# A change to a kernel

A Trainium2 kernel in raw Bass. Each change is traced through the code before it is run; then its result is given, and at the end why.

## The inputs

From the reference program:

~~~python
D_MODEL = 1024
BATCH = 1
SEQ = 1024
DEPTH = 2
CHUNK = 64
N_MEM = 256
Q_BLOCK = 128
RMS_EPS = 1e-6
S5_WIDTH = 512
S5_GROUP = 16
S5_GROUPS = S5_WIDTH // S5_GROUP
S5_STATE = 64
S5_DT_MIN = 1e-3
S5_DT_MAX = 1e-1
MLA_HEADS = 8
MLA_NOPE = 64
MLA_ROPE = 32
MLA_QK = MLA_NOPE + MLA_ROPE
MLA_V = 64
MLA_WIDTH = MLA_HEADS * MLA_V
MLA_Q_LORA = 256
MLA_KV_LORA = 128
ROPE_BASE = 10000.0
M2_INNER = 2 * D_MODEL
M2_HEADDIM = 64
M2_HEADS = M2_INNER // M2_HEADDIM
M2_GROUPS = 4
M2_STATE = 128
M2_CONV = 4
M2_CHUNK = 128
M2_CONV_DIM = M2_INNER + 2 * M2_GROUPS * M2_STATE
M2_DT_MIN = 1e-3
M2_DT_MAX = 1e-1
MEM_HEADS = 4
MEM_HD = 128
MEM_WIDTH = MEM_HEADS * MEM_HD
N_EVEN = (DEPTH + 1) // 2
N_ODD = DEPTH // 2
EVEN_SPLITS = (S5_WIDTH, S5_WIDTH, MLA_Q_LORA, MLA_KV_LORA, MLA_ROPE, MLA_WIDTH, MEM_WIDTH, MEM_WIDTH)
EVEN_IN = sum(EVEN_SPLITS)
EVEN_OUT = S5_WIDTH + MLA_WIDTH + MEM_WIDTH
ODD_SPLITS = (M2_INNER, M2_CONV_DIM, M2_HEADS, MEM_WIDTH, MEM_WIDTH)
~~~

The reference program's inputs, by name, type and shape:

~~~text
x: float32 [1, 1024, 1024]
mem: float32 [1, 256, 1024]
positions: int32 [1, 1024]
norm_g: float32 [2, 1024]
mem_norm_g: float32 [2, 1024]
mem_w_kv: float32 [2, 1024, 1024]
mem_q_norm_g: float32 [2, 128]
mem_k_norm_g: float32 [2, 128]
ev_w_in: float32 [1, 1024, 2976]
ev_w_out: float32 [1, 1536, 1024]
s5_a_re: float32 [1, 32, 64]
s5_a_im: float32 [1, 32, 64]
s5_log_dt: float32 [1, 32]
s5_b_re: float32 [1, 32, 64, 16]
s5_b_im: float32 [1, 32, 64, 16]
s5_c_re: float32 [1, 32, 16, 64]
s5_c_im: float32 [1, 32, 16, 64]
s5_d: float32 [1, 512]
s5_glu_w: float32 [1, 512, 512]
s5_glu_b: float32 [1, 512]
mla_q_a_norm_g: float32 [1, 256]
mla_w_uq: float32 [1, 256, 768]
mla_kv_a_norm_g: float32 [1, 128]
mla_w_ukv: float32 [1, 128, 1024]
mla_q_norm_g: float32 [1, 96]
mla_k_norm_g: float32 [1, 96]
od_w_in: float32 [1, 1024, 6176]
od_w_out: float32 [1, 2560, 1024]
m2_conv_w: float32 [1, 4, 3072]
m2_conv_b: float32 [1, 3072]
m2_dt_bias: float32 [1, 32]
m2_a_log: float32 [1, 32]
m2_d: float32 [1, 32]
m2_norm_g: float32 [1, 2048]
~~~

## The kernel

This version passes the check below. Parts that the changes do not touch are left out, as marked.

~~~python
import math
from contextlib import ExitStack
import concourse.bass as bass
import numpy as np
from concourse import mybir
F32 = mybir.dt.float32
F32R = mybir.dt.float32r
I32 = mybir.dt.int32
ALU = mybir.AluOpType
ACT = mybir.ActivationFunctionType
X = mybir.AxisListType.X
P = 128
D = 1024
S = 1024
TT = S // P
# ... lines 16 to 21 left out
SG, SC, SP_, L = 32, 16, 64, 8
NB = S // L
GQ = 8
NQ = SG // GQ
# ... lines 26 to 45 left out
]
class Plan:
    def __init__(self):
        self.n = 0
        self.base = {}
        self.units = []
        self.unit_last = {}
        self.gate_last = {}
        self.att = {}
        for layer in range(2):
            self.jobs(("mT", layer), MT)
            for i, name in enumerate(KV_UNITS):
                self.unit((layer, name), 1)
                for t in (2 * i, 2 * i + 1):
                    self.jobs(("xT", layer, t), 1)
            if layer:
                self.unit((1, "dt"), 1)
            for half in range(2):
                self.unit((layer, f"q{half}"), 2)
                if not half:
                    self.jobs(("kT", layer), 1)
                if layer and not half:
                    self.jobs(("dtT",), 1)
                self.unit((layer, f"zm{half}"), 2)
                self.jobs(("qss", layer, half), 1)
                self.attention(("mem", layer, half))
                if layer and not half:
                    self.jobs(("cs",), 1)
                self.unit((layer, f"om{half}"), TT)
            if layer == 0:
                self.unit((0, "u0"), 2)
                self.unit((0, "u1"), 2)
                for q in range(NQ):
                    self.jobs(("s5", q), 5)
                    self.unit((0, S5_UNITS[q]), 2)
                    self.jobs(("s5y", q), 1)
                self.unit((0, "zb0"), 2)
                self.jobs(("krT",), 1)
# ... lines 84 to 95 stand in the diff
            else:
                self.unit((1, "bc0"), 2)
                for g in range(GRP):
                    for key in (("x", 0), ("x", 1), ("cT", 0), ("x", 2), ("cT", 1), ("x", 3), ("cT", 2),
                                ("cT", 3), ("cT", 4)):
                        self.jobs((key[0], g, key[1]), 1)
                    for n in range(2):
                        self.unit_of_jobs((1, f"xs{g}{n}"), self.base["x", g, 2 * n + 1])
                    for n in range(2):
                        self.unit_of_gates((1, f"z{g}{n}"), 8 * g + 4 * n + 3)
                    self.jobs(("R", g, 0), 1)
                    self.jobs(("CB0", g), 1)
                    for c in range(TT):
                        self.jobs(("Y", g, c), 1)
                        if c < TT - 1:
                            self.jobs(("R", g, c + 1), 1)
                        self.jobs(("SC", g, c), 1)
                    if g < GRP - 1:
                        self.unit((1, f"bc{g + 1}"), 2)
                    for half in range(2):
                        self.jobs(("yT", g, half), TT // 2)
                        self.unit((1, f"oc{g}{half}"), TT)
    def jobs(self, key, count):
        self.base[key] = self.n
        self.n += count
    def unit(self, key, count):
        self.base[key] = self.n
        self.n += count
        self.unit_last[len(self.units)] = self.n - 1
        self.units.append(key)
    def qkv(self, p, t):
        return self.att["mla", p - 1, "QKV", t] if p else self.base["qkv", 0] + t
    def qkt(self, p, n):
        return self.att["mla", p - 1, "QKT", n] if p else self.base["qkT", 0] + n
    def unit_of_jobs(self, key, last):
        self.unit_last[len(self.units)] = last
        self.units.append(key)
    def unit_of_gates(self, key, last):
# ... lines 134 to 169 left out
def build(nc, a, out):
    plan = Plan()
    J = plan.base
    UNIT = {key: n for n, key in enumerate(plan.units)}
    with ExitStack() as ctx:
        arena_base = (nc.sbuf_base + 31) // 32 * 32
        def at(name, offset, shape, dt=F32):
            return nc.alloc_sbuf_tensor_at(name, [P] + list(shape), dt, offset=arena_base + offset)
        KB = 1024
        XTh = at("XTh", 0, [KD, S], F32R)
        XTl = at("XTl", 32 * KB, [KD, S], F32R)
        Wh = [at(f"Wh{i}", (64 + 16 * i) * KB, [UE], F32R) for i in range(2)]
        Wl = [at(f"Wl{i}", (72 + 16 * i) * KB, [UE], F32R) for i in range(2)]
        RAW = at("RAW", 96 * KB, [UE])
        H = at("H", 104 * KB, [TT, D])
        SCR = 136 * KB
        CON = 200 * KB
        def scr(name, kb, shape, dt=F32):
            return at(name, SCR + int(kb * KB), shape, dt)
# ... lines 189 to 219 left out
        Pre = small_at("Pre", [L + 1, SG])
        Pim = small_at("Pim", [L + 1, SG])
# ... lines 222 to 245 left out
        QSQ = scr("QSQ", 8, [2, S])
        ZM = scr("ZM", 16, [TT, UC])
        YTMh = scr("YTMh", 24, [2, S], F32R)
        YTMl = scr("YTMl", 32, [2, S], F32R)
        PM = [scr(f"PM{i}", 40 + i, [NM]) for i in range(2)]
        PTM = [scr(f"PTM{i}", 42 + i, [MT, P]) for i in range(2)]
        YM = [scr(f"YM{i}", 44 + i, [2 * AD]) for i in range(2)]
        UT = scr("UT", 0, [NQ, L, NB])
        U = scr("U", 16, [GQ, NB])
        TM = scr("TM", 20, [GQ, P])
        VA = scr("VA", 24, [GQ, P])
        VB = scr("VB", 28, [GQ, P])
        YB = scr("YB", 24, [GQ, NB])
        RR = scr("RR", 28, [GQ, NB])
        EA = scr("EA", 32, [GQ, P])
        EB = scr("EB", 36, [GQ, P])
        CO = scr("CO", 40, [GQ, NB])
        SI = scr("SI", 44, [GQ, NB])
        G = scr("G", 48, [GQ, 2 * L - 1, SC])
        CAX = scr("CAX", 44, [GQ * (P + SC)])
        CAF = CAX[:, 0:GQ * P].rearrange("p (g m) -> p g m", g=GQ)
        CAD = CAX[:, :].rearrange("p (g x) -> p g x", g=GQ)
        TG = scr("TG", 20, [2 * L - 1, SC])
        R1 = scr("R1", 48, [GQ, NB])
        R2 = scr("R2", 52, [GQ, NB])
        X1 = scr("X1", 56, [SG, SC])
        X2 = scr("X2", 58, [SG, SC])
        CA = scr("CA", 60, [SG, SC])
        CB = scr("CB", 62, [SG, SC])
        B1 = scr("B1", 16, [SG, SC])
        B2 = scr("B2", 18, [SG, SC])
        s5s = {n: scr(f"s5_{n}", 20 + 0.125 * i, [SG]) for i, n in enumerate(
            ("ar", "ai", "dt", "ard", "ang", "mag", "sin", "cos", "den", "nre", "t1", "t2", "fre", "fim",
             "t3", "t4"))}
        XT4 = scr("XT4", 22, [SG, SC])
        GW_ = scr("GW_", 48, [4, 512])
        ZA = at("ZA", 104 * KB, [NQ, L, NB])
        CQH = at("CQH", 120 * KB, [2, S])
# ... lines 284 to 292 stand in the diff
        KRO = small_at("KRO", [TT, ROPE], offset=layer_small)
# ... lines 294 to 300 stand in the diff
        ANG = scr("ANG", 58, [TT, HR])
        ANG2 = scr("ANG2", 58.5, [TT, HR])
        ANG3 = scr("ANG3", 59, [TT, HR])
        POS = scr("POS", 59.5, [TT], I32)
        POSF = scr("POSF", 59.5 + 0.03125, [TT])
        INV = scr("INV", 59.5625, [HR])
        krss = scr("krss", 59.75, [TT])
        lss = scr("lss", 60, [2, TT])
        rsq = scr("rsq", 60.125, [TT])
        rskv = scr("rskv", 60.25, [TT])
        GQB = scr("GQB", 60.5, [QK])
        GKB = scr("GKB", 61, [QK])
        YL = [scr(f"YL{i}", 62 + 0.5 * i, [P]) for i in range(2)]
        QR = at("QR", 0 * KB, [TT, 2, QK])
        KN = at("KN", 6 * KB, [TT, 2, NOPE])
        VL = [at("VL0", 10 * KB, [TT, 2, VD]), scr("VL1", 12, [TT, 2, VD])]
        SQ = at("SQ", 14 * KB, [TT, 2, QK])
        KF = at("KF", 20 * KB, [TT, 2, QK])
        RT = at("RT", 26 * KB, [TT, 2, HR])
        RT2 = at("RT2", 27 * KB, [TT, 2, HR])
        QT = at("QT", 28 * KB, [2, S])
        KT = at("KT", 36 * KB, [2, S])
        PL = [at(f"PL{i}", (44 + 4 * i) * KB, [S]) for i in range(2)]
        PTL = [at(f"PTL{i}", (52 + 4 * i) * KB, [TT, P]) for i in range(2)]
        QKS = scr("QKS", 61.5, [2, TT * 2])
        KRT = scr("KRT", 44, [S])
        YBh = scr("YBh", 44, [S], F32R)
        YBl = scr("YBl", 48, [S], F32R)
        YBh2 = at("YBh2", 60 * KB, [S], F32R)
        YBl2 = scr("YBl2", 52, [S], F32R)
        YTBh = [YBh, YBh2]
        YTBl = [YBl, YBl2]
        XR = [scr(f"XR{i}", 4.125 * i, [CONV - 1 + S]) for i in range(2)]
        XC = [scr("XC0", 8.25, [S]), scr("XC1", 44, [S])]
        ZC = scr("ZC", 0, [TT, GW])
        XM = scr("XM", 16, [TT, GW])
        BT = scr("BT", 32, [S])
        CT = scr("CT", 36, [S])
# ... lines 339 to 406 left out
        ya_ready, ya_hi = sem("ya_ready"), sem("ya_hi")
# ... lines 408 to 410 left out
        wq_ready = sem("wq_ready")
# ... lines 412 to 424 left out
        def drained(j):
            return slot_free[j % NSLOT], j // NSLOT + 1
# ... lines 427 to 441 left out
        pe_sees, act_sees, pool_sees, dve_sees, sp_sees = (Sees() for _ in range(5))
        att_index = {}
        for key in plan.att:
# ... lines 445 to 451 left out
        def _(pe):
# ... lines 453 to 455 left out
            def unit_begin(key):
                pe.wait_ge(w_lo, pe_sees(w_lo))
# ... lines 458 to 488 left out
            def unit_out(key, yts):
                w, j = unit_begin(key)
                wv = [x[:, :].rearrange("p (k n) -> p k n", k=2) for x in w]
                for t in range(TT):
                    acquire(j + t)
                    for half in range(2):
                        for k in range(2):
                            for c, (p, q) in enumerate(TRI3):
                                ins = pe.matmul(slot(j + t)[:, half * 512:half * 512 + 512],
                                                yts[k][p][:, t * P:t * P + P],
                                                wv[q][:, k, half * 512:half * 512 + 512],
                                                start=(k == 0 and c == 0), stop=(k == 1 and c == 2))
                    ins.then_inc(filled(j + t), 1)
# ... lines 502 to 507 left out
            def attention(key, qt, kt, v, p_sb, pt_sb, y_sb, nk, kdim, vd):
                A = att_index[key]
                for step in range(2 * TT + 5):
                    for what, i in attention_steps(step, key):
# ... lines 512 to 535 left out
                        elif what == "QKV":
                            qkv_product(key[1] + 1, i)
                        elif what == "QKT":
                            qkt_turn(key[1] + 1, i)
                        else:
                            pe.wait_ge(yn_ready, pe_sees(yn_ready))
                            transposes(plan.att[key + ("TR", i)],
                                       [y_sb[i % 2][:, f * P:f * P + P] for f in range(2 * vd // P)])
            def qkv_product(p, t):
                j = plan.qkv(p, t)
                acquire(j)
                for k in range(2):
                    pe.matmul(slot(j)[:, 0:2 * QK], CQ[:, k, t * P:t * P + P],
                              WUQ[:, k, p * 2 * QK:(p + 1) * 2 * QK], start=(k == 0), stop=(k == 1))
                ins = pe.matmul(slot(j)[:, 512:768], CKV[:, t * P:t * P + P],
                                WUKV[:, p * 256:(p + 1) * 256], start=True, stop=True)
                ins.then_inc(filled(j), 1)
            def qkt_turn(p, n):
                if n == 0:
                    pe.wait_ge(qk_final, pe_sees(qk_final))
# ... lines 556 to 573 left out
            def mem_part(layer):
                for t in range(MT):
                    pe.wait_ge(xs_ready, pe_sees(xs_ready))
                    transposes(J["mT", layer] + t, [XS[t % 2][:, k * P:k * P + P] for k in range(KD)])
                pe.wait_ge(*drained(J["mT", layer] + MT - 1))
                for i, name in enumerate(KV_UNITS):
                    unit_token((layer, name), tiles=MT, xt=(MTh, MTl), per=MT)
                    for t in (2 * i, 2 * i + 1):
                        pe.wait_ge(xs_ready, pe_sees(xs_ready))
# ... lines 583 to 587 left out
                for half in range(2):
                    unit_feature((layer, f"q{half}"))
                    if not half:
                        pe.wait_ge(km_ready, pe_sees(km_ready))
# ... lines 592 to 599 left out
                    pe.wait_ge(qsq_ready, pe_sees(qsq_ready))
# ... lines 601 to 612 left out
                    if layer and not half:
                        j = J["cs",]
                        pe.wait_ge(dt_ready, pe_sees(dt_ready))
# ... lines 616 to 621 left out
                    unit_out((layer, f"om{half}"), [(YTMh[:, f, :], YTMl[:, f, :]) for f in range(2)])
            pe.wait_ge(consts_in, pe_sees(consts_in, 16))
# ... lines 624 to 626 left out
            for q in range(NQ):
                j = J["s5", q]
                pe.wait_ge(g_ready, pe_sees(g_ready))
                acquire(j)
                for g in range(GQ):
                    ins = pe.transpose(slot(j)[:, g * P:g * P + P],
                                       G[:, g, 0:L, :].rearrange("p s c -> p (s c)"), ident)
                ins.then_inc(filled(j), 1)
                acquire(j + 1)
                for g in range(GQ):
                    ins = pe.matmul(slot(j + 1)[:, 0:(2 * L - 1) * SC], CAF[:, g, :],
# ... lines 638 to 640 left out
                transposes(j + 2, [TG[:, L - 1 - t:2 * L - 1 - t, :].rearrange("p s c -> p (s c)") for t in range(L)])
                pe.wait_ge(*drained(j))
                pe.wait_ge(u_in, pe_sees(u_in, 16 * L))
# ... lines 644 to 653 left out
                else:
                    unit_feature((0, S5_UNITS[q]))
                pe.wait_ge(rin_ready, pe_sees(rin_ready))
                pe.wait_ge(*drained(j + 2))
                jy = J["s5y", q]
                acquire(jy)
                for g in range(GQ):
                    o = slot(jy)[:, g * P:g * P + P]
                    pe.matmul(o, TM[:, g, :], U[:, g, :], start=True, stop=False)
                    pe.matmul(o[:, 1:NB], EA[:, g, :], R1[:, g, 0:NB - 1], start=False, stop=False)
                    ins = pe.matmul(o[:, 1:NB], EB[:, g, :], R2[:, g, 0:NB - 1], start=False, stop=True)
                ins.then_inc(filled(jy), 1)
            unit_token((0, "zb0"))
            pe.wait_ge(krt_ready, pe_sees(krt_ready))
            narrow_turn(J["krT",], KRT, ROPE)
            unit_token((0, "zb1"))
            for _ in range(NQ):
                pe.wait_ge(gelu_done, pe_sees(gelu_done))
            pe.wait_ge(glu_in, pe_sees(glu_in, 16))
            for i in range(NQ):
                j = J["glu",] + i
                acquire(j)
                for c in range(2):
                    for k in range(NQ):
                        ins = pe.matmul(slot(j)[:, c * 512:c * 512 + 512], GW_[:, k, i * P:i * P + P],
                                        UT[:, k, 4 * c:4 * c + 4, :].rearrange("p s k -> p (s k)"),
                                        start=(k == 0), stop=(k == NQ - 1))
                ins.then_inc(filled(j), 1)
            j = J["lss",]
            acquire(j)
            pe.wait_ge(lsq_ready, pe_sees(lsq_ready))
            for t in range(TT):
                for k in range(2):
                    pe.matmul(slot(j)[:, t:t + 1], SQL[:, k, t * P:t * P + P], small["ones"],
                              start=(k == 0), stop=(k == 1))
                ins = pe.matmul(slot(j)[:, TT + t:TT + t + 1], SQL[:, 2, t * P:t * P + P], small["ones"],
                                start=True, stop=True)
            ins.then_inc(filled(j), 1)
# ... lines 692 to 701 stand in the diff
                for n in range(1, 4):
                    pe.wait_ge(*drained(plan.qkt(p, n)))
                attention(("mla", p), lambda h: QT[:, h, :], lambda h: KT[:, h, :],
                          lambda b, h: VL[p % 2][:, b, h, :], PL, PTL, YL, lambda t: t + 1, QK, VD)
                if p % 2:
                    pe.wait_ge(*drained(plan.att["mla", p, "TR", TT - 1]))
                    unit_out((0, f"ob{p // 2}"), [(YTBh[f][:, :], YTBl[f][:, :]) for f in range(2)])
            mem_part(1)
            unit_feature((1, "bc0"))
            def x_job(g, f):
                j = J["x", g, f]
                acquire(j)
                for half in range(2):
                    for k in range(KD):
                        for c, (p, q) in enumerate(TRI3):
                            ins = pe.matmul(slot(j)[:, half * 512:half * 512 + 512],
                                            wv[p][:, k, (f % 2) * P:(f % 2) * P + P],
                                            (XTh, XTl)[q][:, k, half * 512:half * 512 + 512],
                                            start=(k == 0 and c == 0), stop=(k == KD - 1 and c == 2))
                ins.then_inc(filled(j), 1)
            def turn(g, i):
                pe.wait_ge(xc_ready, xc_seen(g, i))
                src = BT if i == 0 else XC[(i - 1) % 2]
                transposes(J["cT", g, i], [src[:, t * P:t * P + P] for t in range(TT)])
            def xc_seen(g, i):
                return 6 * g + (1 if i == 0 else i + 2)
            def z_tile(g, n):
                unit, t = n // TT, n % TT
                m = 8 * g + n // 2
                if n % TT == 0:
                    pe.wait_ge(w_lo, pe_sees(w_lo))
                if n % 2 == 0 and m >= 2:
                    pe.wait_ge(z_free[m % 2], m // 2)
                w = UNIT[1, f"z{g}{unit}"] % 2
                o = PS[:, NSLOT, (m % 2) * 512 + (n % 2) * UC:(m % 2) * 512 + (n % 2 + 1) * UC]
                wz = [x[w][:, :].rearrange("p (k n) -> p k n", k=KD) for x in (Wh, Wl)]
                for k in range(KD):
                    for c, (p, q) in enumerate(TRI3):
# ... lines 740 to 753 left out
            for g in range(GRP):
                pe.wait_ge(w_lo, pe_sees(w_lo))
# ... lines 756 to 760 left out
                pe.wait_ge(w_lo, pe_sees(w_lo))
# ... lines 762 to 778 left out
                for c in range(TT):
                    j = J["Y", g, c]
                    acquire(j)
                    if c == 0:
                        pe.wait_ge(hs_ready, pe_sees(hs_ready))
# ... lines 784 to 788 left out
                    pe.wait_ge(xd_ready, pe_sees(xd_ready))
                    pe.wait_ge(m_ready, pe_sees(m_ready))
# ... lines 791 to 796 left out
                    pe.wait_ge(xw_ready, pe_sees(xw_ready))
# ... lines 798 to 806 left out
                for half in range(2):
                    for tp in range(TT // 2):
                        if half == 0:
                            pe.wait_ge(yc_ready, pe_sees(yc_ready, 2))
# ... lines 811 to 814 left out
                    unit_out((1, f"oc{g}{half}"), [(YCh[:, f, :], YCl[:, f, :]) for f in range(2)])
        @block.scalar
        def _(act):
            def f(o, i, func, **kw):
                return act.activation(o, i, func, **kw)
# ... lines 820 to 847 left out
            def qkv_out(p, t):
                j = plan.qkv(p, t)
# ... lines 850 to 951 left out
            f(mag8[:, :], s5s["ard"][:, :], ACT.Exp, scale=float(L)).then_inc(s5_exp, 1)
            trig(s5s["t1"][:, :], s5s["t2"][:, :], s5s["sin"][:, :], s5s["cos"][:, :])
            for n in range(2):
                key = (0, f"u{n}")
                begin(key)
                for i in range(2):
                    act.wait_ge(*full(J[key] + i))
                    f(UT[:, 2 * n + i, :, :].rearrange("p s k -> p k s"),
                           slot(J[key] + i).rearrange("p (k s) -> p k s", s=L), ACT.Copy).then_inc(emptied(J[key] + i), 1)
            for q in range(NQ):
                j = J["s5", q]
                act.wait_ge(*full(j))
                if q:
                    act.wait_ge(ym_out, act_sees(ym_out, 16 * L))
# ... lines 966 to 970 left out
                f(TG[:, :, :].rearrange("p s c -> p (s c)"), slot(j + 1)[:, 0:(2 * L - 1) * SC], ACT.Copy
                  ).then_inc(emptied(j + 1), 1)
                act.wait_ge(*full(j + 2))
                f(TM[:, :, :].rearrange("p g (t c) -> p t g c", c=SC),
                  slot(j + 2).rearrange("p (t g c) -> p t g c", t=L, g=GQ), ACT.Copy).then_inc(emptied(j + 2), 1)
# ... lines 976 to 980 left out
                for i in range(2):
                    ju = J[key] + i
                    act.wait_ge(*full(ju))
                    if q < 2:
                        f(ZA[:, 2 * q + i, :, :].rearrange("p s k -> p k s"),
                          slot(ju).rearrange("p (k s) -> p k s", s=L), ACT.Silu).then_inc(emptied(ju), 1)
                    elif q == 2:
                        f(CQH[:, i, :], slot(ju), ACT.Copy).then_inc(emptied(ju), 1)
                    elif i == 0:
                        f(CKVH[:, :], slot(ju), ACT.Copy).then_inc(emptied(ju), 1)
                    if q and i == 0:
                        act.wait_ge(pre_gelu, act_sees(pre_gelu))
                        f(UT[:, q - 1, :, :], UT[:, q - 1, :, :], ACT.Gelu_apprx_tanh).then_inc(gelu_done, 1)
                    if q == 3 and i == 1:
                        f(KRTH[0:ROPE, :], slot(ju)[0:ROPE, :], ACT.Copy).then_inc(emptied(ju), 1)
                jy = J["s5y", q]
                act.wait_ge(*full(jy))
                f(YB[:, :, :].rearrange("p g m -> p (g m)"), slot(jy), ACT.Copy).then_inc(emptied(jy), 1)
            act.wait_ge(*drained(J[0, "ckv"] + 1))
            f(KRT[0:ROPE, :], KRTH[0:ROPE, :], ACT.Copy).then_inc(krt_ready, 1)
            f(CQ[:, :, :], CQH[:, :, :], ACT.Copy)
            f(CKV[:, :], CKVH[:, :], ACT.Copy).then_inc(cq_ready, 1)
            begin((0, "zb0"))
            act.wait_ge(pre_gelu, act_sees(pre_gelu))
            f(UT[:, NQ - 1, :, :], UT[:, NQ - 1, :, :], ACT.Gelu_apprx_tanh).then_inc(gelu_done, 1)
            act.wait_ge(ym_out, act_sees(ym_out, 16 * L))
            for half in range(2):
                key = (0, f"zb{half}")
                if half:
                    begin(key)
                for i in range(2):
                    act.wait_ge(*full(J[key] + i))
                    f(ZB[:, 4 * i:4 * i + 4, half * UC:half * UC + UC],
                      slot(J[key] + i).rearrange("p (t n) -> p t n", t=4), ACT.Silu).then_inc(emptied(J[key] + i), 1)
                if half == 0:
                    j = J["krT",]
                    act.wait_ge(*full(j))
                    f(KR[:, :, :].rearrange("p t n -> p (t n)"), slot(j)[:, 0:TT * ROPE], ACT.Copy
                      ).then_inc(emptied(j), 1)
                    trig(ANG[:, :, :], ANG3[:, :, :], sinT[:, :, :], cosT[:, :, :])
            begin((0, "oa0"))
            def glu_sigmoid(i):
                j = J["glu",] + i
                act.wait_ge(*full(j))
# ... lines 1025 to 1031 stand in the diff
                glu_sigmoid(i)
                glu_hi(i - 1)
            glu_hi(NQ - 1)
            act.wait_ge(*drained(J["lss",]))
            f(lss[:, :, :], lss[:, :, :], ACT.Sqrt).then_inc(root_ready, 1)
            act.wait_ge(rs_ready, act_sees(rs_ready))
            begin((0, "oa1"))
            for t in range(TT):
                qkv_out(0, t)
            root(QKS[:, :, :])
            for n in range(2):
                qt_out(0, n)
            for p in range(4):
                attention(("mla", p), PL, lambda t: t + 1,
                          lambda t: YTBh[p % 2][:, t * P:t * P + P].unsqueeze(1), 1, PTL)
                if p % 2:
                    begin((0, f"ob{p // 2}"))
            mem_part(1)
            def raw(g, n):
                if n in (0, 2, 4):
                    begin((1, f"bc{g}" if n == 0 else f"xs{g}{n // 2 - 1}"))
                j = J[1, f"bc{g}"] + n if n < 2 else J["x", g, n - 2]
                act.wait_ge(*full(j))
                f(XR[n % 2][:, CONV - 1:], slot(j), ACT.Copy).then_inc(emptied(j), 1)
            def z_out(g, m):
                act.wait_ge(z_full[m % 2], (8 * g + m) // 2 + 1)
                half, t = m // 4, 2 * (m % 4)
                f(ZC[:, t:t + 2, half * UC:half * UC + UC],
                  PS[:, NSLOT, (m % 2) * 512:(m % 2) * 512 + 512].rearrange("p (t n) -> p t n", t=2),
                  ACT.Copy).then_inc(z_free[m % 2], 1)
            raw(0, 0)
            raw(0, 1)
            for g in range(GRP):
                for n in range(6):
                    act.wait_ge(conv_done, act_sees(conv_done))
                    dst = (BT, CT, XC[n % 2])[min(n, 2)]
                    f(dst[:, :], dst[:, :], ACT.Silu).then_inc(xc_ready, 1)
                    if n + 2 < 6:
# ... lines 1070 to 1105 left out
        def _(pool):
            def tt(o, x, y, op=ALU.mult):
                return pool.tensor_tensor(o, x, y, op)
# ... lines 1109 to 1111 left out
            def rotate(x1, x2, c, s, t1, t2):
                step(tt(t1, x1, s))
# ... lines 1114 to 1116 left out
                step(tt(x1, x1, t2, ALU.subtract))
                tt(x2, x2, t1, ALU.add)
            def normed_heads(p):
                pool.wait_ge(*drained(plan.qkv(p, TT - 1)))
# ... lines 1121 to 1140 left out
            def split(n):
                pool.wait_ge(w_hi, pool_sees(w_hi))
                e = UE if unit_cols(plan.units[n]) is None else KD * unit_cols(plan.units[n])
                tt(Wl[n % 2][:, 0:e], RAW[:, 0:e], Wh[n % 2][:, 0:e].bitcast(F32), ALU.subtract).then_inc(w_lo, 1)
# ... lines 1145 to 1151 left out
            for layer in range(2):
# ... lines 1153 to 1160 left out
                if layer == 0:
# ... lines 1162 to 1167 left out
                    for k in range(2):
                        tt(SQL[:, k, :], CQ[:, k, :], CQ[:, k, :])
                    tt(SQL[:, 2, :], CKV[:, :], CKV[:, :]).then_inc(lsq_ready, 1)
                    splits((0, "oa0"))
# ... lines 1172 to 1174 left out
                    pool.tensor_scalar(WUKV[:, :], WUKV[:, :], small["kvag"], None, ALU.mult).then_inc(wq_ready, 1)
                    splits((0, "oa1"))
# ... lines 1177 to 1186 left out
                    if c:
                        pool.wait_ge(*drained(J["SC", g, c - 1]))
                    elif g == 0:
                        pool.wait_ge(dt_done, pool_sees(dt_done))
                    if c or g:
                        pool.wait_ge(t2_used, pool_sees(t2_used))
                    hs = slice(g * HG, g * HG + HG)
                    xv = XM[:, c, :].rearrange("p (h n) -> p h n", h=HG)
                    for o, m, fl in ((XD, dtv[:, c, hs], xd_ready), (XW, wst[:, c, hs], xw_ready),
                                     (T2, dskip[:, hs], t2_ready)):
                        tt(o[:, :].rearrange("p (h n) -> p h n", h=HG), xv,
                                   m.unsqueeze(2).to_broadcast([P, HG, HD])).then_inc(fl, 1)
                    if c == 5:
                        splits((1, f"z{g}1"))
                splits((1, f"oc{g}1"))
        @block.vector
        def _(dve):
            def step(ins):
                ins.then_inc(dve_step, 1)
                dve.wait_ge(dve_step, dve_sees(dve_step))
            def tt(o, x, y, op=ALU.mult):
                return dve.tensor_tensor(o, x, y, op)
            def ts(o, x, s1, op0, s2=None, op1=None):
                return dve.tensor_scalar(o, x, s1, s2, op0, op1) if op1 is not None else \
                    dve.tensor_scalar(o, x, s1, None, op0)
            def lo(j, dst, hi_part, src):
                dve.wait_ge(hi_ready, dve_sees(hi_ready))
                tt(dst, src, hi_part.bitcast(F32), ALU.subtract).then_inc(emptied(j), 1)
            def rroot(x, ss, n):
                ts(x, ss, 1.0 / n, ALU.mult, EPS, ALU.add).then_inc(mean_ready, 1)
                dve.wait_ge(root_ready, dve_sees(root_ready))
                step(dve.reciprocal(x, x))
            def normed(src, t, rs, gain, before):
                if before is not None:
                    dve.wait_ge(*full(before))
                dve.scalar_tensor_tensor(XS[t % 2][:, :], src[:, t, :], rs[:, t:t + 1], gain[:, :],
                                         ALU.mult, ALU.mult).then_inc(xs_ready, 1)
# ... lines 1224 to 1231 stand in the diff
            def head_scales(p):
                dve.wait_ge(qsq2_ready, dve_sees(qsq2_ready))
                step(dve.reduce_sum(QKS[:, 0, :].rearrange("p (t h) -> p t h", h=2), SQ[:, :, :, :], X))
                kss = QKS[:, 1, :].rearrange("p (t h) -> p t h", h=2)
                step(dve.reduce_sum(kss, KF[:, :, :, 0:NOPE], X))
                step(tt(kss, kss, krss[:, :].unsqueeze(2).to_broadcast([P, TT, 2]), ALU.add))
                rroot(QKS[:, :, :], QKS[:, :, :], QK)
                dve.memset(trash[:, 2:3], 0.0).then_inc(qks_ready, 1)
            def kt_out(p, n):
                j = plan.qkt(p, n)
                dve.wait_ge(*full(j))
                c0 = 512 * (n - 2)
                dve.tensor_copy(KT[0:QK, :, c0:c0 + 512].rearrange("p h (t x) -> p t h x", x=P),
                                slot(j)[0:QK, :].rearrange("p (t h x) -> p t h x", t=4, h=2)).then_inc(emptied(j), 1)
            def attention(key, pt_sb, y_sb, z, nk, lo_dst, hi_dst, nf, vd, causal):
                A = att_index[key]
                for st in range(2 * TT + 5):
                    if st == NORM_STEP and key[0] == "mla" and key[1] < 3:
                        head_scales(key[1] + 1)
                    for what, i in attention_steps(st, key):
                        if what == "S":
                            j = plan.att[key + ("S", i)]
                            n = nk(i // 2) * P
                            dve.wait_ge(*full(j))
                            if causal:
                                step(dve.memset(slot(j)[0:64, n - 64:n], -1e30))
                            if i >= 4:
                                dve.wait_ge(*drained(plan.att[key + ("S", i - 4)]))
                            step(dve.reduce_max(nmax[:, i % 4:i % 4 + 1], slot(j)[:, 0:n], X))
                            tt(nbias[:, i % 4:i % 4 + 1], nmax[:, i % 4:i % 4 + 1],
                                               nsc_q[:, i // 2, i % 2:i % 2 + 1]).then_inc(bias_ready, 1)
                        elif what == "PT" and not scalar_turns(key, i):
                            j = plan.att[key + ("PT", i)]
                            n = nk(i // 2) * P
                            dve.wait_ge(*full(j))
                            dve.tensor_copy(pt_sb[i % 2][:, 0:nk(i // 2), :].rearrange("p b n -> p (b n)"),
                                                 slot(j)[:, 0:n]).then_inc(emptied(j), 1)
                        elif what == "PV" and i % 2:
                            t = i // 2
                            dve.wait_ge(*drained(plan.att[key + ("S", i)]))
# ... lines 1272 to 1287 left out
            def step_sizes():
# ... lines 1289 to 1300 left out
                step(ts(DTB[:, :, :], DTB[:, :, :], 1.0, ALU.subtract))
# ... lines 1302 to 1310 left out
            def decays():
# ... lines 1312 to 1317 left out
                tt(c2[2], c2[1], c2[0], ALU.subtract).then_inc(cs_ready, 1)
                dve.wait_ge(decay_ready, dve_sees(decay_ready))
                tt(wst[:, :, :], DTC[:, :, :], dtv[:, :, :]).then_inc(dt_done, 1)
            def mem_part(layer):
# ... lines 1322 to 1351 left out
                for half in range(2):
# ... lines 1353 to 1367 left out
                    add_h((layer, f"om{half}"))
            def reduce_angle(x, turns, c):
                step(ts(turns, x, 1.0 / TWO_PI, ALU.mult, MAGIC, ALU.add))
                step(ts(turns, turns, MAGIC, ALU.subtract))
# ... lines 1372 to 1387 left out
            dve.tensor_copy(z["t1"], z["ang"]).then_inc(ang_ready, 1)
            step(ts(th8[:, :], z["ang"], float(L), ALU.mult))
# ... lines 1390 to 1396 left out
            for n in range(2, L + 1):
                step(tt(z["t1"], Pim[:, n - 1, :], Pim[:, 1, :]))
                step(tt(Pre[:, n, :], Pre[:, n - 1, :], Pre[:, 1, :]))
                step(tt(Pre[:, n, :], Pre[:, n, :], z["t1"], ALU.subtract))
                step(tt(z["t1"], Pre[:, n - 1, :], Pim[:, 1, :]))
                step(tt(Pim[:, n, :], Pim[:, n - 1, :], Pre[:, 1, :]))
                step(tt(Pim[:, n, :], Pim[:, n, :], z["t1"], ALU.add))
            step(tt(z["den"], z["ar"], z["ar"]))
            step(tt(z["t1"], z["ai"], z["ai"]))
            step(tt(z["den"], z["den"], z["t1"], ALU.add))
            step(dve.reciprocal(z["den"], z["den"]))
            step(ts(z["nre"], Pre[:, 1, :], 1.0, ALU.subtract))
            step(tt(z["t1"], z["nre"], z["ar"]))
            step(tt(z["t2"], Pim[:, 1, :], z["ai"]))
            step(tt(z["t1"], z["t1"], z["t2"], ALU.add))
            step(tt(z["fre"], z["t1"], z["den"]))
            step(tt(z["t1"], Pim[:, 1, :], z["ar"]))
            step(tt(z["t2"], z["nre"], z["ai"]))
            step(tt(z["t1"], z["t1"], z["t2"], ALU.subtract))
            step(tt(z["fim"], z["t1"], z["den"]))
# ... lines 1417 to 1424 left out
            tt(X2[:, :, :], X2[:, :, :], XT4[:, :, :], ALU.subtract).then_inc(u_ready, 1)
            dve.wait_ge(u_ready, dve_sees(u_ready))
            four = [P, GQ, L, SC]
# ... lines 1428 to 1432 left out
            for q in range(NQ):
# ... lines 1434 to 1437 left out
                pre, pim = (v[:, L - 1::-1, gs].rearrange("p n g -> p g n").unsqueeze(3).to_broadcast(four)
# ... lines 1439 to 1444 left out
                step(dve.memset(G[:, :, L:, :], 0.0))
                step(tt(G[:, :, 0:L, :], pre, x1))
                tt(G[:, :, 0:L, :], G[:, :, 0:L, :], co, ALU.add).then_inc(g_ready, 1)
# ... lines 1448 to 1453 left out
                step(tt(ea, ea, eb, ALU.subtract))
# ... lines 1455 to 1466 left out
                dve.wait_ge(*full(j + 3))
                v = slot(j + 3).rearrange("p (g m) -> p g m", g=GQ)
                tt(R1[:, :, :], CO[:, :, :], v).then_inc(emptied(j + 3), 1)
                dve.wait_ge(*full(j + 4))
                v = slot(j + 4).rearrange("p (g m) -> p g m", g=GQ)
                tt(R2[:, :, :], SI[:, :, :], v).then_inc(emptied(j + 4), 1)
                dve.wait_ge(*drained(j + 4))
                step(tt(R1[:, :, :], R1[:, :, :], R2[:, :, :], ALU.add))
                for g in range(GQ):
                    ins = dve.tensor_tensor_scan(RR[:, g, :], mag8[:, q * GQ + g:q * GQ + g + 1].to_broadcast([P, NB]),
                                                 R1[:, g, :], 0.0, ALU.mult, ALU.add)
                step(ins)
                step(tt(R1[:, :, :], CO[:, :, :], RR[:, :, :]))
                tt(R2[:, :, :], SI[:, :, :], RR[:, :, :]).then_inc(rin_ready, 1)
                dve.wait_ge(rin_ready, dve_sees(rin_ready))
            def rotate(x1, x2, c, s, t1, t2):
                step(tt(t1, x1, s))
                step(tt(t2, x2, s))
                step(tt(x1, x1, c))
                step(tt(x2, x2, c))
                step(tt(x1, x1, t2, ALU.subtract))
                step(tt(x2, x2, t1, ALU.add))
            skip_term(NQ - 1)
            dve.wait_ge(rope_in, dve_sees(rope_in, 64))
            step(dve.tensor_copy(POSF[:, :], POS[:, :]))
            step(tt(ANG[:, :, :], POSF[:, :].unsqueeze(2).to_broadcast([P, TT, HR]),
                    INV[:, :].unsqueeze(1).to_broadcast([P, TT, HR])))
            reduce_angle(ANG[:, :, :], ANG2[:, :, :], ANG3[:, :, :])
            dve.memset(trash[:, 1:2], 0.0).then_inc(ang_ready, 1)
            dve.wait_ge(trig_ready, dve_sees(trig_ready))
            dve.wait_ge(kr_sq, dve_sees(kr_sq))
            step(dve.reduce_sum(krss[:, :], KRS[:, :, :], X))
            step(tt(KRO[:, :, :], KR[:, :, :], GKB[:, NOPE:QK].unsqueeze(1).to_broadcast([P, TT, ROPE])))
            rotate(KRO[:, :, 0:HR], KRO[:, :, HR:ROPE], cosT[:, :, :], sinT[:, :, :], ANG[:, :, :], ANG2[:, :, :])
            def glu_product(i):
                dve.wait_ge(*drained(J["glu",] + i))
                step(tt(YP[:, i, :], YP[:, i, :], UT[:, i, :, :].rearrange("p s k -> p (s k)")))
# ... lines 1504 to 1512 stand in the diff
            for i in range(1, NQ):
                glu_product(i)
                glu_lo(i - 1)
            glu_lo(NQ - 1)
            j = J["lss",]
            dve.wait_ge(*full(j))
            ts(lss[:, 0, :], slot(j)[:, 0:TT], 1.0 / QL, ALU.mult, EPS, ALU.add)
            ts(lss[:, 1, :], slot(j)[:, TT:2 * TT], 1.0 / KL_, ALU.mult, EPS, ALU.add).then_inc(emptied(j), 1)
            dve.wait_ge(root_ready, dve_sees(root_ready))
# ... lines 1522 to 1530 stand in the diff
                scales(QKS[:, 0, :].rearrange("p (t h) -> p t h", h=2), QK ** -0.5)
                attention(("mla", p), PTL, YL, lambda t: ZB[:, t, p * P:p * P + P], lambda t: t + 1,
                          lambda t: YTBl[p % 2][:, t * P:t * P + P].unsqueeze(1),
                          lambda t: YTBh[p % 2][:, t * P:t * P + P].unsqueeze(1), 1, VD, True)
                if p % 2:
                    add_h((0, f"ob{p // 2}"))
            mem_part(1)
            for x in XR:
                step(dve.memset(x[:, 0:CONV - 1], 0.0))
            for g in range(GRP):
                def turned(i):
                    j = J["cT", g, i]
                    dve.wait_ge(*full(j))
                    dst = BM[:, :, :] if i == 0 else XM[:, :, (i - 1) * P:i * P]
                    dve.tensor_copy(dst, slot(j).rearrange("p (t n) -> p t n", t=TT)).then_inc(emptied(j), 1)
                for n in range(6):
                    tile = (16 + g, 20 + g, 4 * g, 4 * g + 1, 4 * g + 2, 4 * g + 3)[n]
                    dst = (BT, CT, XC[n % 2])[min(n, 2)]
                    x = XR[n % 2]
                    dve.wait_ge(*drained(J[1, f"bc{g}"] + n if n < 2 else J["x", g, n - 2]))
                    if n > 3:
                        turned(n - 3)
                    w = small["convw"][:, CONV * tile:CONV * tile + CONV]
                    step(ts(dst[:, :], x[:, 0:S], w[:, 0:1], ALU.mult, small["convb"][:, tile:tile + 1], ALU.add))
                    for k in range(1, CONV):
                        ins = dve.scalar_tensor_tensor(dst[:, :], x[:, k:k + S], w[:, k:k + 1], dst[:, :],
                                                       ALU.mult, ALU.add)
                        if k < CONV - 1:
                            step(ins)
                    ins.then_inc(conv_done, 1)
                    if n == 3:
                        turned(0)
                dve.memset(HS[:, :], 0.0).then_inc(hs_ready, 1)
                dve.wait_ge(hs_ready, dve_sees(hs_ready))
                turned(3)
                turned(4)
                hs = slice(g * HG, g * HG + HG)
# ... lines 1568 to 1571 left out
                def differences(c):
# ... lines 1573 to 1577 left out
                    tt(MD[:, :, :], MD[:, :, :], csb, ALU.subtract).then_inc(diff_ready, 1)
# ... lines 1579 to 1620 left out
                for half in range(2):
# ... lines 1622 to 1626 left out
                    add_h((1, f"oc{g}{half}"))
        @block.sync
        def _(sp):
# ... lines 1630 to 1670 left out
            for i in range(NQ):
                sp.wait_ge(*drained(J[0, f"u{i // 2}"] + i % 2))
                sp.dma_start(a["u_bounce"][i], UT[:, i, :, :].rearrange("p s k -> p (s k)")).then_inc(u_out, 16)
            sp.wait_ge(u_out, sp_sees(u_out, 16 * NQ))
            sp.wait_ge(u_ready, sp_sees(u_ready))
            def load_u(q):
                ub = a["u_bounce"][q].rearrange("(g c) (s k) -> s c g k", c=SC, s=L)
                for s in range(L):
                    sp.dma_start(U[s * SC:s * SC + SC, :, :], ub[s]).then_inc(u_in, 16)
            load_u(0)
            for q in range(NQ):
                yb = a["y_bounce"][q].rearrange("(g c) (s k) -> s c g k", c=SC, s=L)
                loads(UNIT[0, S5_UNITS[q]] + 1)
                sp.wait_ge(*drained(J["s5y", q]))
                for s in range(L):
                    sp.dma_start(yb[s], YB[s * SC:s * SC + SC, :, :]).then_inc(ym_out, 16)
                if q < NQ - 1:
# ... lines 1688 to 1690 left out
                sp.wait_ge(ym_out, sp_sees(ym_out, 16 * L))
# ... lines 1692 to 1700 left out
            for _ in range(NQ):
                sp.wait_ge(pre_gelu, sp_sees(pre_gelu))
            for t in range(NQ, TT):
                sp.dma_start(H[:, t, :], a["h_bounce"][t * P:t * P + P, :]).then_inc(h_in, 16)
            loads(UNIT[0, "oa1"])
            for t in range(NQ):
# ... lines 1707 to 1731 left out
def unit_source(key, a):
# ... lines 1733 to 1735 left out
    at = EV if layer == 0 else OD
# ... lines 1737 to 1749 left out
    if name[:2] == "oa":
# ... lines 1751 to 1769 left out
def kernel(**inputs):
# ... lines 1771 to 1810 left out
    aps["u_bounce"] = nc.dram_tensor("u_bounce", [NQ, P, S], F32, kind="Internal").ap()
    aps["h_bounce"] = nc.dram_tensor("h_bounce", [S, D], F32, kind="Internal").ap()
    aps["y_bounce"] = nc.dram_tensor("y_bounce", [NQ, P, S], F32, kind="Internal").ap()
# ... lines 1814 to 1817 left out
~~~

## The check

Each version is built for the chip and then run in the instruction-level simulator with its race detector on. The run must end, and the outputs must be finite and agree with the reference within bounds. A version can fail by a data race, a semaphore race, a deadlock, NaN or inf, wrong values, a read of memory that it has not written, or a refusal by the build. The simulator fills memory that was never written with NaN and refuses most reads of bytes that still belong to an earlier tile.

## Change 1, to the kernel above

~~~diff
--- before.py
+++ after.py
@@ -84,12 +84,11 @@
                 self.unit((0, "zb1"), 2)
                 self.jobs(("glu",), NQ)
                 self.jobs(("lss",), 1)
-                for half in range(2):
-                    self.unit((0, f"oa{half}"), TT)
+                self.unit((0, "oa0"), TT)
+                self.jobs(("qkv", 0), TT)
+                self.unit((0, "oa1"), TT)
+                self.jobs(("qkT", 0), 4)
                 for p in range(4):
-                    if p == 0:
-                        self.jobs(("qkv", 0), TT)
-                        self.jobs(("qkT", 0), 4)
                     self.attention(("mla", p))
                     if p % 2:
                         self.unit((0, f"ob{p // 2}"), TT)
@@ -284,9 +283,9 @@
         CKVH = at("CKVH", 128 * KB, [S])
         KRTH = at("KRTH", 132 * KB, [S])
         YIN = at("YIN", 132 * KB, [S])
-        YAh = at("YAh", 0, [NQ, S], F32R)
-        YAl = at("YAl", 16 * KB, [NQ, S], F32R)
-        YP = at("YP", 32 * KB, [NQ, S])
+        YP = at("YP", 12 * KB, [NQ, S])
+        YAh = [at(f"YAh{i}", (28 + 16 * i) * KB, [2, S], F32R) for i in range(2)]
+        YAl = [at(f"YAl{i}", (36 + 16 * i) * KB, [2, S], F32R) for i in range(2)]
         CQ = scr("CQ", 16, [2, S])
         CKV = scr("CKV", 40, [S])
         KR = scr("KR", 63, [TT, ROPE])
@@ -294,7 +293,7 @@
         WUQ = scr("WUQ", 0, [2, MH * QK])
         WUKV = scr("WUKV", 6, [MH * (NOPE + VD)])
         ZB = scr("ZB", 24, [TT, 512])
-        SQL = at("SQL", 48 * KB, [3, S])
+        SQL = at("SQL", 0, [3, S])
         KRS = scr("KRS", 56, [TT, ROPE])
         cosT = scr("cosT", 57, [TT, HR])
         sinT = scr("sinT", 57.5, [TT, HR])
@@ -692,10 +691,11 @@
             for half in range(2):
                 for _ in range(2):
                     pe.wait_ge(ya_ready, pe_sees(ya_ready))
-                unit_out((0, f"oa{half}"), [(YAh[:, 2 * half + f, :], YAl[:, 2 * half + f, :]) for f in range(2)])
-            pe.wait_ge(wq_ready, pe_sees(wq_ready))
-            for t in range(TT):
-                qkv_product(0, t)
+                unit_out((0, f"oa{half}"), [(YAh[half][:, f, :], YAl[half][:, f, :]) for f in range(2)])
+                if half == 0:
+                    pe.wait_ge(wq_ready, pe_sees(wq_ready))
+                    for t in range(TT):
+                        qkv_product(0, t)
             for n in range(4):
                 qkt_turn(0, n)
             for p in range(4):
@@ -1025,7 +1025,7 @@
                 f(YP[:, i, :], slot(j), ACT.Sigmoid, bias=small["glub"][:, i:i + 1]).then_inc(emptied(j), 1)
             def glu_hi(i):
                 act.wait_ge(glu_sig, act_sees(glu_sig))
-                f(YAh[:, i, :].rearrange("p (k s) -> p k s", s=L),
+                f(YAh[i // 2][:, i % 2, :].rearrange("p (k s) -> p k s", s=L),
                   YP[:, i, :].rearrange("p (s k) -> p k s", s=L), ACT.Copy).then_inc(ya_hi, 1)
             glu_sigmoid(0)
             for i in range(1, NQ):
@@ -1224,8 +1224,8 @@
             def norm_lo(j, t, dh, dl):
                 lo(j, dl[:, :, t * P:t * P + P], dh[:, :, t * P:t * P + P],
                    slot(j).rearrange("p (k n) -> p k n", k=KD))
-            def add_h(key):
-                for t in range(TT):
+            def add_h(key, t0=0, t1=TT):
+                for t in range(t0, t1):
                     dve.wait_ge(*full(J[key] + t))
                     tt(H[:, t, :], H[:, t, :], slot(J[key] + t), ALU.add).then_inc(emptied(J[key] + t), 1)
                 dve.wait_ge(*drained(J[key] + TT - 1))
@@ -1504,9 +1504,9 @@
                 tt(YP[:, i, :], YP[:, i, :], ZA[:, i, :, :].rearrange("p s k -> p (s k)")).then_inc(glu_sig, 1)
             def glu_lo(i):
                 dve.wait_ge(ya_hi, dve_sees(ya_hi))
-                tt(YAl[:, i, :].rearrange("p (k s) -> p k s", s=L),
+                tt(YAl[i // 2][:, i % 2, :].rearrange("p (k s) -> p k s", s=L),
                    YP[:, i, :].rearrange("p (s k) -> p k s", s=L),
-                   YAh[:, i, :].bitcast(F32).rearrange("p (k s) -> p k s", s=L), ALU.subtract).then_inc(ya_ready, 1)
+                   YAh[i // 2][:, i % 2, :].bitcast(F32).rearrange("p (k s) -> p k s", s=L), ALU.subtract).then_inc(ya_ready, 1)
             for _ in range(NQ):
                 dve.wait_ge(gelu_done, dve_sees(gelu_done))
             glu_product(0)
@@ -1522,9 +1522,10 @@
             step(dve.reciprocal(rsq[:, :], lss[:, 0, :]))
             dve.reciprocal(rskv[:, :], lss[:, 1, :]).then_inc(rs_ready, 1)
             dve.wait_ge(h_in, dve_sees(h_in, 16 * TT))
-            for half in range(2):
-                add_h((0, f"oa{half}"))
+            add_h((0, "oa0"))
+            add_h((0, "oa1"), 0, 3)
             head_scales(0)
+            add_h((0, "oa1"), 3, TT)
             for n in range(2, 4):
                 kt_out(0, n)
             for p in range(4):
~~~

### Trace

1. The hunks, in order.
 - Plan: job order becomes oa0 (8), qkv (8), oa1 (8), qkT (4); it was oa0, oa1, qkv, qkT. This moves PSUM slot numbers and thresholds.
 - Buffers: `YP` moves to 12–28 KB. `YAh`/`YAl` become two pairs: 28–36 and 36–44, then 44–52 and 52–60.
 - `SQL` moves from 48 KB to 0–12 KB.
 - PE: `wq_ready` and the eight `qkv_product(0, t)` move between oa0 and oa1.
 - ACT `glu_hi`: new index `YAh[i // 2][:, i % 2, :]`.
 - DVE `add_h`: gains `t0`, `t1` for its loop.
 - DVE `glu_lo`: the same new indices.
 - DVE after `rs_ready`: oa0, then oa1 tiles 0–2, `head_scales(0)`, oa1 tiles 3–7, then `kt_out`.

2. Plan against PE order. Let b be the base of oa0. Then oa0 is b..b+7, qkv b+8..b+15, oa1 b+16..b+23, qkT b+24..b+27. PE issues `unit_out` for oa0, `qkv_product(0, 0..7)`, `unit_out` for oa1, then `qkt_turn(0, 0..3)`. The two sequences agree, and `plan.qkv(0, t)` reads `self.base["qkv", 0] + t`, so names follow the new bases. The unit list still has oa0 before oa1 with no unit between, so weight buffer parity does not change.

3. Shapes of the split buffers. `[2, S]` F32R is 8 KB per partition, so each pair member fits its 8 KB step. For i = 0, 1 the index is pair 0, rows 0 and 1; for i = 2, 3 it is pair 1. PE reads `YAh[half][:, f, :]` for f = 0, 1 after two `ya_ready` increments per half, and `glu_lo` gives one increment per i in order 0, 1, 2, 3. The reads match the writes.

4. Does `SQL` at 0–12 KB overwrite `XTh` while zb1 is read? PE reads both `XTh` and `XTl` in zb1's products; the old place at 48 KB lay in `XTl`, read by the same matmuls. The Pool waits ahead of the write are in lines left out, so the old wait cannot be quoted. PE executes matmuls in program order, and the same last reader governs both places.

5. Does `YP` at 12–28 KB meet a live tile? Its first write is `glu_sigmoid(0)` after `full(J["glu",])`, and PE issues glu after zb1, so `XTh` is finished with. `SQL` ends at 3 × 4 KB = 12 KB, where `YP` begins, so those two only touch.

6. Do the attention buffers now hit live data earlier? `QR` at 0–6 KB, `KN` at 6–10 KB and `VL0` at 10–14 KB lie over `SQL` and the head of `YP`. `SQL` is read by the lss matmuls; `YP` is last read by `glu_lo(NQ - 1)` on DVE. ACT waits `drained(J["lss",])` and then `rs_ready`, which DVE raises after both, before `qkv_out(0, t)`. `SQ`, `KF` and `RT` (14–28 KB) follow the same products. `QT` and `KT` (28–44 KB) lie over pair 0, read by oa0; their source turns come after oa0 in PE order. `PL` and `PTL` (44–60 KB) lie over pair 1, read by oa1, which precedes every attention score. These accesses close on those waits and on PE's order.

7. Does interleaving qkv between the two `add_h` users stall? DVE empties oa0 at b..b+7 first. ACT empties qkv at b+8..b+15 after `rs_ready`, which DVE has already raised. `begin((0, "oa1"))` precedes `qkv_out`; its body is left out. PE then reaches oa1 at b+16 with slots coming free. Nothing printed blocks to this point.

8. Now the split `add_h`. After the change it reads:
 `for t in range(t0, t1):` with `dve.wait_ge(*full(J[key] + t))` and the add with `.then_inc(emptied(J[key] + t), 1)`, and then, at the loop's own indentation, the unchanged `dve.wait_ge(*drained(J[key] + TT - 1))`.
 With `add_h((0, "oa1"), 0, 3)`, the adds t = 0, 1, 2 empty b+16, b+17, b+18. The next DVE instruction is the wait on `drained(b + 23)`, the last tile and not tile 2.

9. Who can satisfy that wait? `drained(j)` is `slot_free[j % NSLOT], j // NSLOT + 1`: the slot's free count must include its use by job b+23. Only the consumer of job b+23 gives that increment, through `emptied(J[key] + 7)`, and that consumer is DVE's own `add_h((0, "oa1"), 3, TT)`, queued after `head_scales(0)`, behind the wait.

10. Could another increment make up the count? A later job of the same slot can be filled only after `acquire`, which takes the slot once its earlier use is freed; so no later consumer raises that semaphore beyond what job b+23 still owes. Each printed consumer increments once per job. The threshold stays one short at least.

11. The rest of the machine at that moment. PE goes on with oa1 into the slots that tiles 0–2 freed, then stops at `acquire`, because tiles 3 onward are never emptied. NSLOT's line is left out, but eight tiles or fewer slots change only how far PE gets: DVE still waits on itself. ACT finishes `qkv_out` and then waits for the scales that `head_scales(0)` should give. DVE executes a wait on its own queue before any instruction behind it (the Trainium skill's PSUM page calls the VectorE queue strict FIFO), so the later adds cannot pass it.

12. The remaining calls. `add_h((0, "oa0"))`, the `om`, `ob` and `oc` calls use the defaults 0..8, so the final wait then follows the add of tile 7 and closes. Only the call with `t1 = 3` waits for work it has not issued.

13. Weighing. The overlays and the job order hold on the printed waits, with Pool's unseen wait the only open point. The wait on `drained(J[key] + TT - 1)` in the partial call fails on every schedule, independent of timing: DVE blocks on an increment that sits behind it in its own queue. The forecast is a hang at oa1, after three tiles have been added.

Verdict before the run: it deadlocks (chance of passing: 3 in 100).

### Result

The version deadlocked.

~~~text
DeadlockException: Deadlock detected!
simulate(): machine quiescent with 54 timeline(s) still parked — deadlock:
  core 0 I-11709: parked on SemWait { wait: SyncWait { sync_type: semaphore, id: 147, ant_name: Some("mean_ready"), wait_mode: sem_ge_imm, wait_value: Some(4), wait_reg: None }, receive_overhead_ns: 8 }
  core 0 I-12897: parked on SemWait { wait: SyncWait { sync_type: semaphore, id: 130, ant_name: Some("qks_ready"), wait_mode: sem_ge_imm, wait_value: Some(1), wait_reg: None }, receive_overhead_ns: 35 }
[cut]
~~~

## Trying a fix

Steps 8 and 9 found it. In the printed part of the cut message, `mean_ready` at 4 and `qks_ready` at 1 likely await `head_scales(0)`, held behind `drained(J[key] + TT - 1)`. The closing wait must name the call's own last tile, `t1 - 1`; the other calls keep theirs.

~~~diff
--- before.py
+++ after.py
@@ -1229,5 +1229,5 @@
                     dve.wait_ge(*full(J[key] + t))
                     tt(H[:, t, :], H[:, t, :], slot(J[key] + t), ALU.add).then_inc(emptied(J[key] + t), 1)
-                dve.wait_ge(*drained(J[key] + TT - 1))
+                dve.wait_ge(*drained(J[key] + t1 - 1))
             def head_scales(p):
                 dve.wait_ge(qsq2_ready, dve_sees(qsq2_ready))
~~~

The partial call now waits for tile 2, whose add stands just ahead of it, so `head_scales(0)` can issue and the second call finishes tiles 3 to 7. Slot counts and space totals stay the same. The hang may have hidden a race on the moved buffers during oa1 or the first attention, since Pool's waits are left out; the printed orderings make that the smaller risk. Chance of passing: 83 in 100.

The patched version passed the check.

The run confirms that the wait in `add_h` was the fault and that no second one lay behind it in the simulator; the patched version was not run on a chip. The patch cures the fault and gives up nothing of the change, the split call included. The DVE wait itself is not among the printed lines of the message, and the link from the parked waits to `head_scales(0)` rests partly on left-out lines. No hunk was tested alone, so none is proven singly.

## Why change 1 failed

The rule comes from the code: a wait must not depend on an increment queued behind it on the same engine. Before the change each call of `add_h` ran through all TT tiles, so the closing wait named a tile whose add had just been issued. The PSUM page calls the VectorE queue strict FIFO, so a chip would hang too (not run).

The trace in hindsight. The forecast was right, and steps 8 and 9 decided it.

One slip: step 13 calls Pool's unseen wait "the only open point", but step 7 also left the body of `begin` unseen. The patched version keeps the new layout and job order and passed, so it bears out what steps 4 to 7 conclude, in the simulator alone.

To carry over. When a loop helper gains a start and end argument, check every statement of the helper that still uses the old full bound. In a partial call, a wait on the last item can depend on work the same engine has queued behind it.
